# A change to a kernel

A Trainium2 kernel in Tile. Each change is traced through the code before it is run; then its result is given, and at the end why.

## The inputs

From the reference program:

~~~python
D_MODEL = 1024
BATCH = 1
SEQ = 512
DEPTH = 1
GRID_W = 64
CTX_LEN = 256
D_MIX = D_MODEL
D_POOL = D_MIX // 2
POOL_WINDOWS = (2, 4, 8, 16)
POOL_GW = D_POOL // len(POOL_WINDOWS)
D_ATTN = D_MIX - D_POOL
NA_HEADS = 8
NA_HEAD_DIM = D_ATTN // NA_HEADS
NA_KH_MAX = 8
NA_KW = 16
D_IN = D_POOL + 3 * D_ATTN
PEER_HEADS = 8
PEER_NKEYS = 128
PEER_N_EXPERTS = PEER_NKEYS * PEER_NKEYS
PEER_TOPK = 16
PEER_DKEY = 256
PEER_TOKEN_BLOCK = 128
N_MOD = 6
EPS = 1e-6
kernel_name = 'hybrid_pool_natten_peer_dit_layer'
_drawn_inputs = setup_inputs
def setup_inputs(seed: int = 0) -> dict:
    key = jax.random.key(seed)
    ks = jax.random.split(key, 18)
    f32 = jnp.float32
    D = D_MODEL
    def nrm(k, shape, s):
        return jax.random.normal(k, shape, f32) * s
    return {
        'x': nrm(ks[0], (BATCH, SEQ, D), 1.0),
        'c': nrm(ks[1], (BATCH, D), 1.0),
        'ctx': nrm(ks[2], (BATCH, CTX_LEN, D), 1.0),
        'c_ctx': nrm(ks[3], (D,), 1.0),
        'ada_w': nrm(ks[4], (DEPTH, D, N_MOD * D), 0.5 * D ** -0.5),
        'ada_b': nrm(ks[5], (DEPTH, N_MOD * D), 0.01),
        'norm1_g': 1.0 + nrm(ks[6], (DEPTH, D), 0.05),
        'w_in': nrm(ks[7], (DEPTH, D, D_IN), D ** -0.5),
        'pool_w': nrm(ks[8], (DEPTH, len(POOL_WINDOWS), POOL_GW, POOL_GW), POOL_GW ** -0.5),
        'pool_scale': 1.0 + nrm(ks[9], (DEPTH, D_POOL), 0.1),
        'na_rpb': nrm(ks[10], (DEPTH, NA_HEADS, 2 * NA_KH_MAX - 1, 2 * NA_KW - 1), 0.2),
        'w_out': nrm(ks[11], (DEPTH, D_MIX, D), D_MIX ** -0.5),
        'norm2_g': 1.0 + nrm(ks[12], (DEPTH, D), 0.05),
        'peer_wq': nrm(ks[13], (DEPTH, D, PEER_HEADS * PEER_DKEY), D ** -0.5),
        'peer_keys': nrm(ks[14], (DEPTH, PEER_HEADS, 2, PEER_NKEYS, PEER_DKEY // 2), (PEER_DKEY // 2) ** -0.5),
        'peer_u': nrm(ks[15], (DEPTH, PEER_N_EXPERTS, D), D ** -0.5),
        'peer_v': nrm(ks[16], (DEPTH, PEER_N_EXPERTS, D), 0.5),
        'final_g': 1.0 + nrm(ks[17], (D,), 0.05),
    }
def setup_inputs(seed=0):
    import zlib
    import numpy as np
    out = dict(_drawn_inputs(seed))
    spreads = {}
    factors = {'ctx': 2.667, 'ada_b': 4.277, 'norm1_g': 4.156, 'na_rpb': 8.0, 'norm2_g': 2.827}
    for name, (base, spread) in spreads.items():
        noise = np.random.default_rng([zlib.crc32(name.encode()), seed]).standard_normal(out[name].shape)
        drawn = base * np.exp(spread * noise) if base else spread * noise
        out[name] = jnp.asarray(drawn.astype(out[name].dtype))
    for name, factor in factors.items():
        out[name] = (out[name] * factor).astype(out[name].dtype)
    return out
~~~

## The kernel

This version passes the check below. Parts that the changes do not touch are left out, as marked.

~~~python
from contextlib import ExitStack
import concourse.bass as bass
import concourse.tile as tile
from concourse import mybir
F32 = mybir.dt.float32
F32R = mybir.dt.float32r
BF = mybir.dt.bfloat16
F16 = mybir.dt.float16
I32 = mybir.dt.int32
U32 = mybir.dt.uint32
AF = mybir.ActivationFunctionType
OP = mybir.AluOpType
AX = mybir.AxisListType
P = 128
D = 1024
KC = D // P
SEQ = 512
CTX = 256
H = 8
NK = 128
TOPK = 16
# ... lines 22 to 33 stand in the diff
GSCALE = 32768.0
WCH = 4
SIZES = [16 // (a + 1) for a in range(16)]
STARTS = [sum(SIZES[:a]) for a in range(16)]
NCAND = sum(SIZES)
WINDOWS = (2, 4, 8, 16)
def build(tc, A, out, taps=None):
    nc = tc.nc
    es = ExitStack()
    with es:
        _build(tc, nc, es, A, out, taps or {})
def _build(tc, nc, es, A, out, taps):
    PS = bass.MemoryType.PSUM
    persist = es.enter_context(tc.tile_pool(name="persist", bufs=1))
    stream = es.enter_context(tc.tile_pool(name="stream", bufs=1))
    dram = es.enter_context(tc.tile_pool(name="dram", bufs=1, space=bass.MemoryType.DRAM))
    ps1 = es.enter_context(tc.tile_pool(name="ps1", bufs=2, space=PS))
# ... lines 51 to 53 left out
    act = nc.scalar.activation
    def mm3(o, lh, ll, rh, rl, start, stop):
        nc.tensor.matmul(o, lh, rh, start=start, stop=False)
        nc.tensor.matmul(o, lh, rl, start=False, stop=False)
        nc.tensor.matmul(o, ll, rh, start=False, stop=stop)
    def split(x, hi, lo):
        act(hi, x, AF.Copy)
        nc.vector.tensor_sub(lo, x, hi.bitcast(F32))
    dma_engines = [nc.sync]
    def load_raw(src, eng=None):
# ... lines 64 to 73 stand in the diff
    nc.sync.dma_start(small, A["small"])
    g1T, g2T, psc, adab = small[:, 0:8], small[:, 8:16], small[:, 16:20], small[:, 20:68]
    edge, ccr, identf = small[:, 68:132], small[:, 132:148], small[:, 148:276]
    mhalf = persist.tile([P, 8], F32, name="mhalf")
    nc.vector.memset(mhalf, -0.5)
    xq = [persist.tile([P, D], F32, name=f"xq{t}") for t in range(4)]
    front = ExitStack()
    fp = front.enter_context(tc.tile_pool(name="front", bufs=1))
    psf = front.enter_context(tc.tile_pool(name="psf", bufs=2, space=PS))
    modT = fp.tile([P, 48, 2], F32, name="modT")
    cc = fp.tile([P, KC, 2], F32, name="cc")
    ccf = cc.rearrange("p k c -> p (k c)")
    et = fp.tile([P, 16], F32, name="et")
    act(et, ccr, AF.Exp, scale=-1.0)
# ... lines 88 to 90 left out
    ones = persist.tile([P, P], F32, name="ones")
    nc.vector.memset(ones, 1.0)
    def load_ada(c, kp):
        t = stream.tile([P, 2, D], F32, tag="raw", name="awr", bufs=3)
        nc.sync.dma_start(t, A["ada"][c, kp])
        return t
    def ada_dve(c, pool, tag, bufs):
        acc = pool.tile([P, D], F32, tag=tag, name="aacc", bufs=bufs)
        for kp in range(4):
            w = load_ada(c, kp)
            for j in range(2):
                k = 2 * kp + j
                if k == 0:
                    nc.vector.tensor_scalar(acc, w[:, j, :], cc[:, k, 0:1], None, op0=OP.mult)
                else:
                    nc.vector.scalar_tensor_tensor(acc, w[:, j, :], cc[:, k, 0:1], acc, op0=OP.mult, op1=OP.add)
        return acc
    def ada_col(c, acc):
        pt = ps1.tile([P, 512], F32, tag="p1", name="pcol")
        for k in range(KC):
            nc.tensor.matmul(pt[:, k:k + 1], acc[:, k * P:(k + 1) * P], ones[:, 0:1], start=True, stop=True)
        nc.vector.tensor_add(modT[:, 8 * c:8 * c + 8, 0], pt[:, 0:8], adab[:, 8 * c:8 * c + 8])
    def ada_row(c, acc, row, pool):
        for n in range(2):
            b = pool.tile([1, 512], F32, tag="pr" if pool is fp else "cand", name="brow", bufs=3 if pool is fp else 1)
            hs = slice(n * 512, (n + 1) * 512)
            nc.scalar.dma_start(b, A["ada_b"][c:c + 1, hs])
            nc.vector.tensor_add(acc[0:1, hs], acc[0:1, hs], b)
            pt = ps1.tile([P, 512], F32, tag="p1", name="prow")
            nc.tensor.matmul(pt, ones, acc[:, n * 512:(n + 1) * 512], start=True, stop=True)
            act(row[:, n * 512:(n + 1) * 512], pt, AF.Copy)
    ws = {}
    cxt = []
    def ld_x(t):
        nc.sync.dma_start(xq[t], A["x"][t * P:(t + 1) * P, :])
    def ld_c(t):
        c_ = fp.tile([P, D], F32, tag="cx", name="cx", bufs=2)
        nc.sync.dma_start(c_, A["ctx"][t * P:(t + 1) * P, :])
        cxt.append(c_)
    VNA = fp.tile([P, 6, 512], F32, name="vn")
    VN = [VNA[:, t, :] for t in range(6)]
    QZ = [fp.tile([P, 2, SEQ], F32, name=f"qz{j}") for j in range(4)]
    hhi = persist.tile([P, KC, SEQ], F32R, tag="hhi", name="hhi")
    hlo = persist.tile([P, KC, SEQ], F32R, tag="hlo", name="hlo")
# ... lines 135 to 140 left out
    for c, kp in ((0, 0), (1, 0), (0, 1), (1, 1), (0, 2), (0, 3), (1, 2)):
        if c == 0:
            ws[c, kp] = stream.tile([P, 2, D], F32, tag="wlo" if kp % 2 else "whi", name="aw0", bufs=2)
        else:
            ws[c, kp] = stream.tile([P, 2, D], F32, tag="raw", name="aw1", bufs=3)
        nc.sync.dma_start(ws[c, kp], A["ada"][c, kp])
    def rstd_of(x, pool):
        st = pool.tile([P, 2], F32, tag="st", name="st", bufs=4)
        scr = pool.tile([P, D], BF, tag="pool", name="sq", bufs=3)
        act(scr, x, AF.Square, accum_out=st[:, 0:1])
# ... lines 151 to 175 stand in the diff
        dg = fp.tile([P, 4, P], F32, tag="pr", name="dg", bufs=3)
        rs = [rstd_of(x, fp) for x in tiles]
        for t, r in enumerate(rs):
            nc.vector.tensor_scalar(dg[:, t, :], identf, r, None, op0=OP.mult)
        return dg
    def raw_T(tiles, dg, raw_of, runs, ks):
        for k in ks:
            pt = psf.tile([P, 512], F32, tag="TOS"[k % 3], name="pT")
            for t, x in enumerate(tiles):
                nc.tensor.matmul(pt[:, t * P:(t + 1) * P], x[:, k * P:(k + 1) * P], dg[:, t, :], start=True, stop=True)
            for dst, src in runs:
                if len(tiles) == 4:
                    act(dst(raw_of(k)), src(pt), AF.Copy)
                else:
                    nc.vector.tensor_copy(dst(raw_of(k)), src(pt))
    def modulate(raw_of, e, hi, lo):
        for k in range(KC):
            r = raw_of(k)
            act(r, r, AF.Identity, bias=modT[:, k, e:e + 1], scale=am1[:, k, e:e + 1])
            nc.vector.tensor_copy(hi[:, k, :], r)
            nc.vector.tensor_sub(lo[:, k, :], r, hi[:, k, :].bitcast(F32))
    craw = VNA[:, 0:4, :].rearrange("p a (b c) -> p (a b) c", c=CTX)
    c_of = lambda k: craw[:, k, :]
    x_of = lambda k: QZ[k // 2][:, k % 2, :]
    xruns = [(lambda t: t[:, 64:448], lambda p: p[:, 0:384]),
             (edges, lambda p: p[:, 384:512].rearrange("p (a c) -> p a c", c=64))]
    dgc = diag(cxt)
    raw_T(cxt, dgc, c_of, [(lambda t: t, lambda p: p[:, :CTX])], range(KC))
    dgx = diag(xq)
    acc0 = fp.tile([P, 2, D], F32, tag="m8", name="aacc2", bufs=2)
    pts = [ps1.tile([P, 512], F32, tag="p1", name="pada") for _ in range(2)]
    def ada0(kp, e):
        for j in range(2):
            k = 2 * kp + j
            if k == 0:
                nc.vector.tensor_scalar(acc0[:, e, :], ws[0, kp][:, j, :], cc[:, k, e:e + 1], None, op0=OP.mult)
            else:
                nc.vector.scalar_tensor_tensor(acc0[:, e, :], ws[0, kp][:, j, :], cc[:, k, e:e + 1], acc0[:, e, :],
                                               op0=OP.mult, op1=OP.add)
# ... lines 215 to 220 left out
    def mod_col(e):
        pt = psf.tile([P, 512], F32, tag="TO"[e], name="pcol2")
        for k in range(KC):
            nc.tensor.matmul(pt[:, k:k + 1], acc0[:, e, k * P:(k + 1) * P], ones[:, 0:1], start=True, stop=True)
        return lambda: nc.vector.tensor_add(modT[:, 0:8, e], pt[:, 0:8], adab[:, 0:8])
    raw_T(xq, dgx, x_of, xruns, range(0, 4))
# ... lines 227 to 229 left out
    w_raw = load_raw(A["w_in"][4])
    ws[1, 3] = fp.tile([P, 2, D], F32, tag="m8", name="aw1", bufs=2)
    for e in range(2):
        nc.sync.dma_start(ws[1, 3][:, e, :], A["ada"][1, 3][:, e, :])
    raw_T(xq, dgx, x_of, xruns, range(4, 6))
# ... lines 235 to 237 left out
    raw_T(xq, dgx, x_of, xruns, range(6, 8))
# ... lines 239 to 242 left out
    w_first = load_split(None, w_raw)
    ada1(3)
    mod_col(0)()
    rows = [fp.tile([2, 512], F32, tag="pr", name="arow", bufs=3) for _ in range(2)]
    pt = psf.tile([P, 512], F32, tag="O", name="pada2")
    act(rows[0], pts[0][0:2, :], AF.Copy)
    nc.vector.tensor_copy(rows[1], pts[1][0:2, :])
    for k in range(KC):
        nc.tensor.transpose(pt[:, 2 * k:2 * k + 2], rows[k // 4][:, (k % 4) * P:(k % 4 + 1) * P], identf[0:2, 0:2])
    nc.vector.tensor_add(modT[:, 8:16, :], pt[:, 0:16].rearrange("p (a c) -> p a c", c=2),
                         adab[:, 8:16][:, :, None].to_broadcast([P, 8, 2]))
    am1 = fp.tile([P, KC, 2], F32, name="am1")
    nc.vector.scalar_tensor_tensor(am1, modT[:, 8:16, :], 1.0, g1T[:, :, None].to_broadcast([P, KC, 2]),
                                   op0=OP.add, op1=OP.mult)
    mod1 = mod_col(1)
    chi = fp.tile([P, KC, CTX], F32R, tag="m8", name="chi", bufs=2)
    clo = fp.tile([P, KC, CTX], F32R, tag="m8", name="clo", bufs=2)
    modulate(x_of, 0, hhi, hlo)
    mod1()
    w_next = load_split(A["w_in"][5])
    modulate(c_of, 1, chi, clo)
    KT = [fp.tile([P, SEQ + CTX], F32, name=f"kT{j}") for j in range(4)]
    for j in range(4):
        nc.vector.memset(QZ[j][64:128, 0, :], 0.0)
        nc.vector.memset(QZ[j][0:64, 1, :], 0.0)
    xps = []
    g1row = persist.tile([P, D], F32, tag="row", name="g1row")
# ... lines 270 to 276 stand in the diff
            for n in range(2):
                hs = slice(n * 512, (n + 1) * 512)
                b = fp.tile([1, 512], F32, tag="pr", name="brow5", bufs=3)
                nc.sync.dma_start(b, A["ada_b"][5:6, hs])
                pt = ps1.tile([P, 512], F32, tag="p1", name="prow5")
                nc.tensor.matmul(pt[0:1, :], ones[:, 0:1], acc[:, hs], start=True, stop=True)
                nc.vector.tensor_add(b, b, pt[0:1, :])
                nc.sync.dma_start(g2_dram[:, hs], b)
        else:
            ada_col(c, acc)
# ... lines 287 to 340 stand in the diff
        nc.scalar.dma_start(pw, A["pool_w"][g])
        s = fp.tile([P, 528], F32, tag="pool", name="pl", bufs=3)
        nc.vector.tensor_add(s[:, 1:528], x[:, 0:527], x[:, 1:528])
        lo_, hi_ = 1, 528
        step = 1
        while step * 2 < w:
            s2 = fp.tile([P, 528], F32, tag="pool", name="pl", bufs=3)
            a, b = lo_ + step, hi_ - step
            nc.vector.tensor_add(s2[:, a:b], s[:, a - step:b - step], s[:, a + step:b + step])
            s, lo_, hi_, step = s2, a, b, step * 2
        hw = w // 2
        nc.vector.tensor_mul(s[:, 8:8 + hw], s[:, 8:8 + hw], edge[:, g * 16:g * 16 + hw])
        nc.vector.tensor_mul(s[:, 520 - hw:520], s[:, 520 - hw:520], edge[:, g * 16 + 8:g * 16 + 8 + hw])
        po = fp.tile([P, 512], F32, tag="pool", name="po", bufs=3)
        sv = s[:, 8:520].rearrange("p (r c) -> p c r", c=64)
        xv = x[:, 8:520].rearrange("p (r c) -> p c r", c=64)
        pv = po.rearrange("p (c r) -> p c r", r=8)
        for d0, s0, n in ((0, 8, 48), (48, 0, 8), (56, 56, 8)):
            nc.vector.scalar_tensor_tensor(pv[:, d0:d0 + n, :], sv[:, s0:s0 + n, :], 1.0 / w, xv[:, s0:s0 + n, :],
# ... lines 360 to 369 stand in the diff
    def ld_bias(n):
        if n < len(steps):
            b, h = steps[n]
            if b in (0, 3):
                nc.sync.dma_start(BIA[:, h, :], A["bias"][h, b // 3])
                act(BIA[:, h, :], BIA[:, h, :], AF.Copy, scale=-1.0)
    sums, ops = {}, {}
    def scores(b, h):
        kt, qs = KT[h // 2], QZ[h // 2][:, h % 2, b * P:(b + 1) * P]
        sp = psf.tile([P, 512], F32, tag="S", name="ps")
        if b < 3:
            nc.tensor.matmul(sp[:, 0:256], qs, kt[:, b * P:b * P + 256], start=True, stop=True)
            kb = [b, b + 1, 4, 5]
        else:
            nc.tensor.matmul(sp[:, 0:128], qs, kt[:, 0:P], start=True, stop=True)
            nc.tensor.matmul(sp[:, 128:256], qs, kt[:, 384:512], start=True, stop=True)
            kb = [0, 3, 4, 5]
        nc.tensor.matmul(sp[:, 256:512], qs, kt[:, SEQ:SEQ + CTX], start=True, stop=True)
        if h == 0:
            sums[b] = fp.tile([P, 2, H], F32, tag="sums", name="sums", bufs=2)
        pr = fp.tile([P, 512], F32, tag="pr", name="pr", bufs=3)
        st = fp.tile([P, 1], F32, tag="ast", name="ast", bufs=6)
        halves = lambda z: z.rearrange("p (a n) -> p a n", n=256)
        nc.vector.tensor_tensor_reduce(halves(pr), halves(sp), BIA[:, h::H - h, :], op0=OP.add, op1=OP.min,
# ... lines 394 to 399 stand in the diff
            nc.tensor.transpose(tp[:, j * P:(j + 1) * P], pr[:, j * P:(j + 1) * P], identf)
        pT = fp.tile([P, 528], F32, tag="pool", name="pT", bufs=3)[:, :512]
        act(pT, tp, AF.Copy)
        return b, h, pT, kb
    def values(b, h, pT, kb):
        if h == 0:
            ops[b] = psf.tile([P, 512], F32, tag="O", name="op")
        hs = slice(h * 64, (h + 1) * 64)
        for j in range(4):
            nc.tensor.matmul(ops[b][:, hs], pT[:, j * P:(j + 1) * P], VN[kb[j]][:, hs], start=j == 0, stop=j == 3)
    def normalise(b):
        nc.vector.reciprocal(sums[b][:, 1, :], sums[b][:, 0, :])
        ob = fp.tile([P, 528], F32, tag="xp", name="ob", bufs=4)[:, :512]
        heads = lambda z: z.rearrange("p (h d) -> p h d", d=64)
        nc.vector.tensor_mul(heads(ob), heads(ops[b]), sums[b][:, 1, :, None].to_broadcast([P, H, 64]))
        return ob
    def mix(b, ob):
        pt = ps1.tile([P, 512], F32, tag="p1", name="pmix")
        for j in range(4):
            nc.tensor.transpose(pt[:, j * P:(j + 1) * P], ob[:, j * P:(j + 1) * P], identf)
        dst = slice(b * P, (b + 1) * P)
        src = pt.rearrange("p (k q) -> p k q", q=P)
        act(mixh[:, 4:8, dst], src, AF.Copy)
        nc.vector.tensor_sub(mixl[:, 4:8, dst], src, mixh[:, 4:8, dst].bitcast(F32))
# ... lines 424 to 430 stand in the diff
        pt = ps1.tile([P, 512], F32, tag="p1", name="po")
        for k in range(KC):
            mm3(pt[:, :256], mixh[:, k, ts_], mixl[:, k, ts_],
                whi[:, k, :], wlo[:, k, :], k == 0, k == KC - 1)
# ... lines 435 to 452 stand in the diff
            q2.append(turn(*q1.pop(0)))
        if len(q2) > 1 or (n >= NS4 and q2):
            b, h, pT, kb = q2.pop(0)
            values(b, h, pT, kb)
            if h == H - 1:
                q3.append((b, n, normalise(b)))
        if q3 and (n > q3[0][1] or n >= NS4):
            b, _, ob = q3.pop(0)
            mix(b, ob)
# ... lines 462 to 469 stand in the diff
        tap(f"x1_{t}", xq[t])
    srcs = [A["wq"][n] for n in range(8)] + [A["u4"][n] for n in range(NK // 2)]
    raws, parts = {}, {}
    def ld(n):
        if n < len(srcs):
            raws[n] = load_raw(srcs[n])
    def sp_hi(n):
        if n < len(srcs):
            hi = stream.tile([P, KC, 256], F32R, tag="whi", name="whi", bufs=2)
            act(hi, raws[n], AF.Copy)
            parts[n] = [hi, None]
    def sp_lo(n):
        if n < len(srcs):
            lo = stream.tile([P, KC, 256], F32R, tag="wlo", name="wlo", bufs=2)
            nc.vector.tensor_sub(lo, raws.pop(n), parts[n][0].bitcast(F32))
            parts[n][1] = lo
    for n in range(3):
        ld(n)
    sp_hi(0)
    sp_lo(0)
# ... lines 490 to 501 stand in the diff
    ctx_manual = es.enter_context(tc.manual_schedule())
    w_dram = dram.tile([NTB, P, NK, TW], F32, name="w_dram")
    a_dram = dram.tile([NAHEAD // 2, P, 2, TD], F32, name="a_dram")
    def prod(n, half, cols):
        whi, wlo = parts[n]
        cs = slice(half * P, half * P + P)
        pt = ps1.tile([P, 512], F32, tag="p1", name="pa")
        for k in range(KC):
            mm3(pt[:, :cols], whi[:, k, cs], wlo[:, k, cs], hhi[:, k, :cols], hlo[:, k, :cols], k == 0, k == KC - 1)
        return pt
    route = ExitStack()
    kp = route.enter_context(tc.tile_pool(name="route", bufs=1))
    psk = route.enter_context(tc.tile_pool(name="psk", bufs=2, space=PS))
    rank = kp.tile([P, 32], F32, name="rank")
    nc.sync.dma_start(rank, A["rank"])
# ... lines 517 to 522 left out
    TBS = (3, 0, 1, 2)
# ... lines 524 to 526 left out
    def wq_unit(hp):
        if hp % 2 == 0:
            keyt[hp // 2] = qp.tile([P, 2, NK], F32, tag="keys", name="keys", bufs=4)
            nc.sync.dma_start(keyt[hp // 2], A["keys"][:, hp:hp + 2, :])
        pt = prod(hp // 2, hp % 2, SEQ)
        qts[hp] = qp.tile([P, SEQ], F32, tag="qT", name="pqT", bufs=8)
        act(qts[hp], pt, AF.Copy)
# ... lines 534 to 544 left out
    def topk_unit(q, t):
        sp = psk.tile([P, 512], F32, tag="S", name="psc")
        for j in range(4):
            hp = 4 * q + j
            nc.tensor.matmul(sp[:, j * P:(j + 1) * P], qts[hp][:, t * P:(t + 1) * P], keyt[hp // 2][:, hp % 2, :],
                             start=True, stop=True)
        sc = qp.tile([P, 4, NK], F32, tag="sc", name="sc", bufs=2)
        act(sc, sp.rearrange("p (a n) -> p a n", n=NK), AF.Copy)
        top16([(SV[t][:, 4 * q + j, :], SI[t][:, 4 * q + j, :], sc[:, j, :]) for j in range(4)])
    state = dict(ahead=0, pair=None)
    def ahead_unit():
        i = state["ahead"]
        if i >= NAHEAD:
            return
        state["ahead"] += 1
        n, e = divmod(i, 2)
        if e == 0:
            sp_lo(8 + n + 1)
            ld(8 + n + 4)
            state["pair"] = late.tile([P, 2, TD], F32, tag="a2", name="apair", bufs=2)
        pt = prod(8 + n, e, TD)
        act(state["pair"][:, e, :], pt[:, :TD], AF.Gelu)
        if e == 1:
            nc.scalar.dma_start(a_dram[n], state["pair"])
            if i < NAHEAD - 1:
                sp_hi(8 + n + 2)
    ld(3)
    sp_hi(1)
    for u in range(20):
        if u < 16:
            if u % 2 == 0:
                sp_lo(u // 2 + 1)
                ld(u // 2 + 4)
            wq_unit(u)
            if u % 2 == 1:
# ... lines 580 to 590 stand in the diff
    nc.gpsimd.iota(iota, pattern=[[2, NK // 2], [1, 2]], base=0, channel_multiplier=0,
                   allow_small_or_imprecise_dtypes=True)
    ED = persist.tile([P, P], I32, name="eD")
    GD = persist.tile([P, P], F32, name="gD")
    slots = {}
    post = []
    BUFS = {"cand": 1, "sib": 1, "dsi": 1, "jN": 1, "iN": 1, "posb": 1, "bN": 1}
    TAGS = {"geb": ("ohi", 1), "prd": ("G", 4)}
    def new_route(name, shape, dt):
        tag, bufs = TAGS.get(name, (name, BUFS.get(name, 2)))
        return wp_.tile(shape, dt, tag=tag, name=name, bufs=bufs)
    def decode(t, new):
        sv4 = SV[t].rearrange("p (h s) k -> p h s k", s=2)
        cand = new("cand", [P, H, NCAND], F32)
        for a in range(8):
            n = SIZES[a]
            nc.vector.tensor_add(cand[:, :, STARTS[a]:STARTS[a] + n],
                                 sv4[:, :, 0, a:a + 1].to_broadcast([P, H, n]), sv4[:, :, 1, 0:n])
        nc.vector.tensor_add(cand[:, :, STARTS[8]:], sv4[:, :, 0, 8:16],
                             sv4[:, :, 1, 0:1].to_broadcast([P, H, 8]))
        tv = new("tv", [P, H, 16], F32)
        pos = new("pos", [P, H, 16], U32)
        rows = [(tv[:, h, :], pos[:, h, :], cand[:, h, :]) for h in range(H)]
# ... lines 614 to 617 left out
        ge = new("ge", [P, H, 16], F32)
        gs = new("gs", [P, H], F32)
        nc.vector.tensor_sub(ge, tv, tv[:, :, 0:1].to_broadcast([P, H, 16]))
        act(ge, ge, AF.Exp)
        yield 0.3
        NS = H * 16
# ... lines 624 to 626 left out
        for s_ in range(2):
            nc.vector.tensor_copy(sib[:, s_].rearrange("p (k h) -> p k h", h=H), si4[:, s_])
        dsi = new("dsi", [P, 2, NS, 2], F16)
        nc.vector.tensor_copy(dsi[:, :, 0:H], sib[:, :, 0:H][:, :, :, None].to_broadcast([P, 2, H, 2]))
        nc.vector.tensor_sub(dsi[:, :, H:], sib[:, :, H:][:, :, :, None].to_broadcast([P, 2, NS - H, 2]),
                             sib[:, :, :NS - H][:, :, :, None].to_broadcast([P, 2, NS - H, 2]))
# ... lines 633 to 639 left out
        gebd, prdd = (z.rearrange("p r (h a x) -> p (r h) a x", h=H, x=2) for z in (geb, prd))
        def at_least(x, m):
            nc.vector.tensor_tensor(gebr, x.rearrange("p (a x) -> p a x", x=2)[:, None].to_broadcast(BR),
                                    rankp[:, m][:, :, None, :].to_broadcast(BR), op=OP.is_ge)
        def tree(dst):
            n = 8
            while n > 1:
                nc.vector.tensor_add(prd[:, 0:n], prd[:, 0:n], prd[:, n:2 * n])
                n //= 2
            nc.vector.tensor_add(dst, prd[:, 0], prd[:, 1])
# ... lines 650 to 653 left out
        nc.vector.tensor_reduce(gs, ge, AX.X, OP.add)
        nc.vector.reciprocal(gs, gs)
        gate = GD.rearrange("p (h k) -> p h k", k=16) if t == 3 else ge
        nc.vector.tensor_mul(gate, ge, gs[:, :, None].to_broadcast([P, H, 16]))
# ... lines 658 to 667 left out
        if t == 3:
            nc.vector.scalar_tensor_tensor(ED, iN, float(NK), jN, op0=OP.mult, op1=OP.add)
# ... lines 670 to 674 left out
        post.append([2, lambda: transposed(t, iN, jN, flat(gate), new)])
    def transposed(t, iN, jN, gate, new):
        tp = psk.tile([P, 512], F32, tag="S", name="ptr")
        for j, z in enumerate((iN, jN, gate)):
            nc.tensor.transpose(tp[:, j * P:(j + 1) * P], z, identf)
        PAIR = [P, P, 2]
        sl = kp.tile([P, 4, P, 2], F16, name=f"sl{t}")
        for m in range(2):
            act(sl[:, m], tp[:, m * P:(m + 1) * P][:, :, None].to_broadcast(PAIR), AF.Copy)
        gT = new("gT", [P, P], F32)
        act(gT, tp[:, 256:384], AF.Copy, scale=GSCALE)
        act(sl[:, 2], gT[:, :, None].to_broadcast(PAIR), AF.Copy)
        slots[t] = sl
        post.append([1, lambda: nc.vector.tensor_sub(sl[:, 3], gT[:, :, None].to_broadcast(PAIR), sl[:, 2])])
# ... lines 689 to 691 left out
    def wbatch_dve(t, tb):
        sl = slots[t]
        def bc(m):
            return sl[:, m, tb * TB:(tb + 1) * TB, :][:, :, None, :].to_broadcast(BSH)
        ohi = wp_.tile(BSH, F16, tag="ohi", name="ohi", bufs=1)
        ohj = wp_.tile(BSH, F16, tag="ohj", name="ohj", bufs=2)
        nc.vector.tensor_tensor(ohi, iotab, bc(0), op=OP.is_equal)
        nc.vector.tensor_tensor(ohj, iotab, bc(1), op=OP.is_equal)
        G = []
        for m in range(2):
            gm = wp_.tile(BSH, F16, tag="G", name="gm", bufs=4)
            nc.vector.tensor_mul(gm, ohi, bc(2 + m))
            G.append(gm)
        return t, tb, ohj, G
    def wbatch_pe(t, tb, ohj, G):
        w, b = divmod(tb * TB, TW)
# ... lines 708 to 711 left out
        for q in range(TB // 4):
# ... lines 713 to 718 left out
            act(stg[:, :, o0:o0 + 4], wp.rearrange("p t i -> p i t"), AF.Copy, scale=1.0 / GSCALE)
        if b + TB == TW:
            nc.scalar.dma_start(w_dram[t * (P // TW) + w], stg)
    def wphase():
        pend = None
        for t in (0, 1, 2):
            for tb in range(P // TB):
                nxt = wbatch_dve(t, tb)
                if pend is not None:
                    wbatch_pe(*pend)
                pend = nxt
# ... lines 730 to 739 stand in the diff
                z[0] -= 1
                if z[0] == 0:
                    post.remove(z)
                    z[1]()
    for t in (0, 1, 2):
        for cost in decode(t, new_route):
            pace(cost / UNIT_DVE)
    g2row = late.tile([P, D], F32, name="g2row")
    for _ in wphase():
        pace(UNIT_W)
    assert not post
    while state["ahead"] < NAHEAD:
        ahead_unit()
    route.close()
    mp = es.enter_context(tc.tile_pool(name="mainp", bufs=1))
    psa = es.enter_context(tc.tile_pool(name="psa", bufs=1, space=PS))
    acc = [[psa.tile([P, 512], F32, name=f"acc{t}_{c}") for c in range(2)] for t in range(TD // P)]
    accD = mp.tile([P, D], F32, name="accD")
    dots = persist.tile([P, P], F32, name="dots")
# ... lines 759 to 761 left out
    def g_issue(m):
        if m < len(gops):
            kind, s = gops[m]
            r = mp.tile([P, D], F32, tag="gr", name="gr", bufs=4)
            grows[m] = r
            nc.gpsimd.indirect_dma_start(out=r, out_offset=None, in_=A[kind],
                                         in_offset=bass.IndirectOffsetOnAxis(ap=ED[:, s:s + 1], axis=0))
    def g_use(m):
        kind, s = gops[m]
        r = grows.pop(m)
        if kind == "u":
            nc.vector.scalar_tensor_tensor(r, r, 1.0, h2D, op0=OP.mult, op1=OP.mult, accum_out=dots[:, s:s + 1])
            if s % 16 == 15:
                c = slice(s - 15, s + 1)
                act(wD[:, c], dots[:, c], AF.Gelu)
                nc.vector.tensor_mul(wD[:, c], wD[:, c], GD[:, c])
        else:
            nc.vector.scalar_tensor_tensor(accD, r, wD[:, s:s + 1], accD, op0=OP.mult, op1=OP.add)
    na, nf = NAHEAD // WCH, (NK - NAHEAD) // WCH
    order = [na, na + 1]
    ia = 0
    for f in range(2, nf):
        while ia < na and ia * (nf - 1) < (f - 1) * na:
            order.append(ia)
            ia += 1
        order.append(na + f)
# ... lines 788 to 791 left out
    for x in range(-1, NK):
        if x + 3 < NK and seq[x + 3] >= NAHEAD and seq[x + 3] % 2 == 0:
            loads.append(("u", seq[x + 3] // 2))
        if 0 <= x + 1 < NK and seq[x + 1] % 2 == 1:
            loads.append(("v", seq[x + 1] // 2))
# ... lines 797 to 799 left out
    for k, l in enumerate(loads):
# ... lines 801 to 804 left out
    def issue(k):
# ... lines 806 to 810 left out
        if ring[k] == 0:
            r = stream.tile([P, KC * 256], F32, tag="raw", name="raw", bufs=3)
# ... lines 813 to 817 left out
        else:
            r = r.rearrange("p (a d) -> p a d", d=D)
            nc.sync.dma_start(r, A["v"][2 * n * P:(2 * n + 2) * P, :].rearrange("(a p) d -> p a d", p=P))
# ... lines 821 to 826 left out
    alist = [i // 2 for i in seq if i < NAHEAD and i % 2 == 0]
    aidx = [0]
    def load_a():
        if aidx[0] < len(alist):
            n = alist[aidx[0]]
            aidx[0] += 1
            ap_ = late.tile([P, 2, TD], F32, tag="a2", name="apair2", bufs=2)
# ... lines 834 to 842 left out
    def m_u(x):
        if x < NK and seq[x] >= NAHEAD and seq[x] % 2 == 0:
            n = seq[x] // 2
            if parts[8 + n][1] is None:
                sp_lo(8 + n)
                consumed("u", n)
    def m_uh(x):
        if x < NK and seq[x] >= NAHEAD and seq[x] % 2 == 0 and 8 + seq[x] // 2 not in parts:
            sp_hi(8 + seq[x] // 2)
    def m_a(x):
        if x < NK and seq[x] >= NAHEAD:
# ... lines 854 to 857 left out
    def m_vh(x):
        if x < NK:
            vh = mp.tile([P, D], F32R, tag="vh", name="vh", bufs=3)
            act(vh, vrs[seq[x]], AF.Copy)
            vs[seq[x]] = [vh, None]
    def m_vl(x):
        if x < NK:
            i = seq[x]
            vl = mp.tile([P, D], F32R, tag="vl", name="vl", bufs=3)
# ... lines 867 to 870 left out
    def m_wa(x):
        if x < NK:
# ... lines 873 to 876 left out
            act(wah, avals[i], AF.Copy)
# ... lines 878 to 886 left out
    def m_c(x, tbs, cols=(0, 1)):
        wah, wal = was[seq[x]]
        vh, vl = vs[seq[x]]
        for t in tbs:
            ts_ = slice(t * P, (t + 1) * P)
            for c in cols:
                cs = slice(c * 512, (c + 1) * 512)
# ... lines 894 to 896 left out
    def fin_g():
        nc.sync.dma_start(g2row, bass.AP(tensor=g2_dram.tensor, offset=g2_dram.offset, ap=[[0, P], [1, D]]))
        fgrow.append(stream.tile([P, KC * 256], F32, tag="raw", name="fgrow", bufs=3)[:, :D])
        nc.sync.dma_start(fgrow[0], bass.AP(tensor=A["fg"].tensor, offset=A["fg"].offset, ap=[[0, P], [1, D]]))
    def fin_y(t, c):
        if c == 0:
            fin[t] = (mp.tile([P, D], F32, tag="gr", name="y", bufs=4), mp.tile([P, 4], F32, tag="fst", name="fst", bufs=4))
        y, st = fin[t]
        cs = slice(c * 512, (c + 1) * 512)
        nc.vector.tensor_mul(y[:, cs], accD[:, cs] if t == 3 else acc[t][c], g2row[:, cs])
        nc.vector.tensor_add(y[:, cs], y[:, cs], xq[t][:, cs])
        scr = mp.tile([P, 512], F32, tag="wt", name="sq", bufs=2)
        act(scr, y[:, cs], AF.Square, accum_out=st[:, c:c + 1])
    def fin_z(t, c):
        y, st = fin[t]
        cs = slice(c * 512, (c + 1) * 512)
# ... lines 913 to 915 left out
    def fin_o(t):
        y, st = fin[t]
        nc.vector.scalar_tensor_tensor(st[:, 2:3], st[:, 1:2], 1.0 / D, st[:, 2:3], op0=OP.mult, op1=OP.add)
        nc.gpsimd.tensor_tensor(st[:, 3:4], st[:, 2:3], mhalf[:, 0:1], op=OP.pow)
        for c in range(2):
            cs = slice(c * 512, (c + 1) * 512)
# ... lines 922 to 955 left out
    for _ in range(2):
# ... lines 957 to 1017 left out
def _layout(inp):
# ... lines 1019 to 1030 left out
    bias = np.full((H, 2, P, 256), NEG, f)
# ... lines 1032 to 1076 left out
def make(arrays, taps=()):
    import concourse.bacc as _bacc
    nc = _bacc.Bacc("TRN2", target_bir_lowering=False, num_devices=1)
    A = {k: nc.dram_tensor("in_" + k, v.shape, mybir.dt.from_np(v.dtype), kind="ExternalInput").ap()
         for k, v in arrays.items()}
    out = nc.dram_tensor("out_0", (SEQ, D), F32, kind="ExternalOutput").ap()
    T = {k: nc.dram_tensor(k, s, dt, kind="ExternalOutput").ap() for k, s, dt in taps}
# ... lines 1084 to 1096 left out
~~~

## The check

Each version is built for the chip and then run in the instruction-level simulator with its race detector on. The run must end, and the outputs must be finite and agree with the reference within bounds. A version can fail by a data race, a semaphore race, a deadlock, NaN or inf, wrong values, a read of memory that it has not written, or a refusal by the build. The simulator fills memory that was never written with NaN and refuses most reads of bytes that still belong to an earlier tile. Tile gives a tile its slot at its first write; tiles of one tag take their slots in the order in which the code first writes them, while other ready work may be reordered; a deadlock over slots is found when the kernel is built.

## Change 1, to the kernel above

~~~diff
--- before.py
+++ after.py
@@ -22,12 +22,12 @@
 EPS = 1e-6
 NEG = -1e30
 TD = 384
-NAHEAD = 52
-UNIT_DVE = 3.02
-UNIT_W = 1.02
+NAHEAD = 56
+UNIT_DVE = 2.85
+UNIT_W = 1.05
+HOLD = 2
 GF, GA = 2, 1
 GX = 5
-N5 = 17
 TW = 32
 NTB = TD // TW
 TB = 16
@@ -64,10 +64,10 @@
         t = stream.tile([P, KC, 256], F32, tag="raw", name="raw", bufs=3)
         (eng or nc.sync).dma_start(t, src)
         return t
-    def load_split(src, t=None):
+    def load_split(src, t=None, pool=None):
         t = t or load_raw(src)
-        hi = stream.tile([P, KC, 256], F32R, tag="whi", name="whi", bufs=2)
-        lo = stream.tile([P, KC, 256], F32R, tag="wlo", name="wlo", bufs=2)
+        hi = (pool or stream).tile([P, KC, 256], F32R, tag="m8" if pool else "whi", name="whi", bufs=2)
+        lo = (pool or stream).tile([P, KC, 256], F32R, tag="m8" if pool else "wlo", name="wlo", bufs=2)
         split(t, hi, lo)
         return hi, lo
     small = persist.tile([P, 276], F32, name="small")
@@ -151,25 +151,6 @@
         nc.vector.tensor_scalar(st[:, 1:2], st[:, 0:1], 1.0 / D, EPS, op0=OP.mult, op1=OP.add)
         nc.gpsimd.tensor_tensor(st[:, 0:1], st[:, 1:2], mhalf[:, 0:1], op=OP.pow)
         return st[:, 0:1]
-    def norm_T(tiles, a_of, b_of, hi, lo, runs, pool, pst, keep=None):
-        n = len(tiles)
-        dg = pool.tile([P, 4, P], F32, tag="pr", name="dg", bufs=3)
-        for t, x in enumerate(tiles):
-            r = rstd_of(x, pool)
-            nc.vector.tensor_scalar(dg[:, t, :], identf, r, None, op0=OP.mult)
-        for k in range(KC):
-            pt = pst.tile([P, 512], F32, tag="T", name="pT")
-            for t in range(n):
-                nc.tensor.matmul(pt[:, t * P:(t + 1) * P], tiles[t][:, k * P:(k + 1) * P], dg[:, t, :],
-                                 start=True, stop=True)
-            tmp = pool.tile([P, 512], F32, tag="pr", name="htmp", bufs=3)
-            for dst, src in runs:
-                act(dst(tmp), src(pt), AF.Identity, bias=b_of(k), scale=a_of(k))
-            w = n * P
-            nc.vector.tensor_copy(hi[:, k, :w], tmp[:, :w])
-            nc.vector.tensor_sub(lo[:, k, :w], tmp[:, :w], hi[:, k, :w].bitcast(F32))
-            if keep is not None:
-                keep(k, tmp)
     def edges(t):
         return t.rearrange("p (a c) -> p a c", c=64)[:, ::7, :]
     def diag(tiles):
@@ -270,7 +251,7 @@
     a2 = persist.tile([P, KC], F32, name="a2")
     g2_dram = dram.tile([1, D], F32, name="g2_dram")
     def ada_more(c):
-        acc = ada_dve(c, fp, "m8", 2)
+        acc = ada_dve(c, fp, "cx", 2)
         if c == 2:
             ada_row(2, acc, g1row, fp)
         elif c == 5:
@@ -287,54 +268,12 @@
         if c == 4:
             nc.vector.tensor_scalar_add(a2, modT[:, 32:40, 0], 1.0)
             nc.vector.tensor_mul(a2, a2, g2T)
+    ADA_AT = {6: 2, 7: 3, 1: 4, 3: 5}
     def order_kj(g):
         if g == 4:
             return [(k, j) for k in range(KC) for j in range(2)]
         return [(k, j) for j in range(2) for k in range(KC)]
-    for g in (4, 5, 6, 7, 2, 3, 0, 1):
-        whi, wlo = {4: w_first, 5: w_next}.get(g) or load_split(A["w_in"][g])
-        if g in (3, 0, 1):
-            ada_more({3: 2, 0: 3, 1: 4}[g])
-        sec, half = divmod(g, 2)
-        if sec == 3:
-            for t in range(6):
-                pt = psf.tile([P, 512], F32, tag="S", name="pz")
-                sh, sl = (hhi, hlo) if t < 4 else (chi, clo)
-                c0 = (t if t < 4 else t - 4) * P
-                for k in range(KC):
-                    mm3(pt[:, :256], sh[:, k, c0:c0 + P], sl[:, k, c0:c0 + P], whi[:, k, :], wlo[:, k, :],
-                        k == 0, k == KC - 1)
-                act(VN[t][:, half * 256:half * 256 + 256], pt[:, :256], AF.Copy)
-            continue
-        pzs = [psf.tile([P, 512], F32, tag="S", name="pz") for _ in range(2)]
-        for k, j in order_kj(g):
-            cs = slice(j * P, (j + 1) * P)
-            mm3(pzs[j], whi[:, k, cs], wlo[:, k, cs], hhi[:, k, :], hlo[:, k, :], k == 0, k == KC - 1)
-        if g == 4:
-            start.close()
-        for j in range(2):
-            jj = half * 2 + j
-            cs = slice(j * P, (j + 1) * P)
-            pt = pzs[j]
-            if sec == 2:
-                act(KT[jj][:, :SEQ], pt, AF.Copy)
-                pc = psf.tile([P, 512], F32, tag="O", name="pz2")
-                for k in range(KC):
-                    mm3(pc[:, :CTX], whi[:, k, cs], wlo[:, k, cs], chi[:, k, :], clo[:, k, :], k == 0, k == KC - 1)
-                act(KT[jj][:, SEQ:], pc[:, :CTX], AF.Copy)
-            elif sec == 1:
-                for e in range(2):
-                    r = slice(e * 64, e * 64 + 64)
-                    act(QZ[jj][r, e, 0:384], pt[r, 64:448], AF.Copy, scale=-0.125)
-                    act(QZ[jj][r, e, 384:512].rearrange("p (a c) -> p a c", c=64), edges(pt[r, :]), AF.Copy, scale=-0.125)
-            else:
-                xp = fp.tile([P, 528], F32, tag="xp", name="xp", bufs=4)
-                nc.vector.memset(xp[:, 0:8], 0.0)
-                nc.vector.memset(xp[:, 520:528], 0.0)
-                act(xp[:, 8:520].rearrange("p (r c) -> p r c", c=64), pt.rearrange("p (c r) -> p r c", r=8), AF.Copy)
-                xps.append(xp)
-    mixh = persist.tile([P, KC, SEQ], F32R, tag="hhi", name="mixh")
-    mixl = persist.tile([P, KC, SEQ], F32R, tag="hlo", name="mixl")
+    pooled = []
     def pooling(g, x):
         w = WINDOWS[g]
         pw = fp.tile([P, P], F32, tag="pw", name="pw", bufs=2)
@@ -360,10 +299,9 @@
                                            op0=OP.mult, op1=OP.subtract)
         pt = ps1.tile([P, 512], F32, tag="p1", name="pp")
         nc.tensor.matmul(pt, pw, po, start=True, stop=True)
-        ps_ = fp.tile([P, 512], F32, tag="pool", name="psd", bufs=3)
-        act(ps_, pt, AF.Copy, scale=psc[:, g:g + 1])
-        nc.vector.tensor_copy(mixh[:, g, :], ps_)
-        nc.vector.tensor_sub(mixl[:, g, :], ps_, mixh[:, g, :].bitcast(F32))
+        if not pooled:
+            pooled.append(fp.tile([P, 4, 512], F32, tag="m8", name="psd", bufs=2))
+        act(pooled[0][:, g, :], pt, AF.Copy, scale=psc[:, g:g + 1])
     BIA = fp.tile([P, H + 1, 256], F32, name="bias")
     nc.vector.memset(BIA[:, H, :], 0.0)
     steps = [(b, h) for b in range(4) for h in range(H)]
@@ -394,6 +332,65 @@
                                        scale=1.0, scalar=3.0e38, accum_out=st)
         act(pr, pr, AF.Exp, bias=st, scale=-1.0, accum_out=sums[b][:, 0, h:h + 1])
         return b, h, pr, kb
+    q1 = []
+    def to_qz(jj, pt):
+        for e in range(2):
+            r = slice(e * 64, e * 64 + 64)
+            act(QZ[jj][r, e, 0:384], pt[r, 64:448], AF.Copy, scale=-0.125)
+            act(QZ[jj][r, e, 384:512].rearrange("p (a c) -> p a c", c=64), edges(pt[r, :]), AF.Copy, scale=-0.125)
+    def early_scores():
+        for n in range(H):
+            ld_bias(n)
+        for n in range(2):
+            q1.append(scores(*steps[n]))
+    for g in (4, 5, 6, 7, 0, 1, 2, 3):
+        whi, wlo = {4: w_first, 5: w_next}.get(g) or load_split(A["w_in"][g])
+        if g in ADA_AT:
+            ada_more(ADA_AT[g])
+        sec, half = divmod(g, 2)
+        if sec == 3:
+            for t in range(6):
+                pt = psf.tile([P, 512], F32, tag="S", name="pz")
+                sh, sl = (hhi, hlo) if t < 4 else (chi, clo)
+                c0 = (t if t < 4 else t - 4) * P
+                for k in range(KC):
+                    mm3(pt[:, :256], sh[:, k, c0:c0 + P], sl[:, k, c0:c0 + P], whi[:, k, :], wlo[:, k, :],
+                        k == 0, k == KC - 1)
+                act(VN[t][:, half * 256:half * 256 + 256], pt[:, :256], AF.Copy)
+            continue
+        pzs = [psf.tile([P, 512], F32, tag="T" if g == 3 and j else "S", name="pz") for j in range(2)]
+        for k, j in order_kj(g):
+            cs = slice(j * P, (j + 1) * P)
+            if g == 3 and j == 1 and k == 0:
+                to_qz(2, pzs[0])
+                early_scores()
+            mm3(pzs[j], whi[:, k, cs], wlo[:, k, cs], hhi[:, k, :], hlo[:, k, :], k == 0, k == KC - 1)
+        if g == 4:
+            start.close()
+        for j in range(2):
+            jj = half * 2 + j
+            cs = slice(j * P, (j + 1) * P)
+            pt = pzs[j]
+            if sec == 2:
+                act(KT[jj][:, :SEQ], pt, AF.Copy)
+                pc = psf.tile([P, 512], F32, tag="O", name="pz2")
+                for k in range(KC):
+                    mm3(pc[:, :CTX], whi[:, k, cs], wlo[:, k, cs], chi[:, k, :], clo[:, k, :], k == 0, k == KC - 1)
+                act(KT[jj][:, SEQ:], pc[:, :CTX], AF.Copy)
+            elif sec == 1:
+                if jj != 2:
+                    to_qz(jj, pt)
+            else:
+                xp = fp.tile([P, 528], F32, tag="xp", name="xp", bufs=4)
+                nc.vector.memset(xp[:, 0:8], 0.0)
+                nc.vector.memset(xp[:, 520:528], 0.0)
+                act(xp[:, 8:520].rearrange("p (r c) -> p r c", c=64), pt.rearrange("p (c r) -> p r c", r=8), AF.Copy)
+                xps.append(xp)
+                pooling(jj, xp)
+    mixh = persist.tile([P, KC, SEQ], F32R, tag="hhi", name="mixh")
+    mixl = persist.tile([P, KC, SEQ], F32R, tag="hlo", name="mixl")
+    act(mixh[:, 0:4, :], pooled[0], AF.Copy)
+    nc.vector.tensor_sub(mixl[:, 0:4, :], pooled[0], mixh[:, 0:4, :].bitcast(F32))
     def turn(b, h, pr, kb):
         tp = psf.tile([P, 512], F32, tag="T", name="tp")
         for j in range(4):
@@ -424,7 +421,7 @@
     wout = {}
     def out_unit(g, t):
         if g not in wout:
-            wout[g] = load_split(A["w_out"][g])
+            wout[g] = load_split(A["w_out"][g], pool=fp if g == 2 else None)
         whi, wlo = wout[g]
         cs = slice(g * 256, (g + 1) * 256)
         ts_ = slice(t * P, (t + 1) * P)
@@ -435,18 +432,13 @@
         tmp = fp.tile([P, 256], F32, tag="otmp", name="otmp", bufs=1)
         nc.vector.tensor_mul(tmp, pt[:, :256], g1row[:, cs])
         nc.vector.tensor_add(xq[t][:, cs], xq[t][:, cs], tmp)
-    for n in range(H):
-        ld_bias(n)
-    q1, q2, q3 = [], [], []
-    units = {20: (0, 0), 23: (0, 1), 26: (1, 0), 29: (1, 1), 31: (0, 2), 33: (1, 2)}
+    q2, q3 = [], []
+    units = {15: (0, 0), 19: (1, 0), 22: (0, 1), 25: (2, 0), 28: (1, 1), 31: (0, 2), 33: (2, 1), 34: (1, 2), 35: (2, 2)}
     NS4 = len(steps)
     for n in range(NS4 + 5):
-        if n in (2, 6, 10, 14):
-            pooling((n - 2) // 4, xps[(n - 2) // 4])
-        if n == N5:
-            ada_more(5)
         if n < NS4:
-            q1.append(scores(*steps[n]))
+            if n >= 2:
+                q1.append(scores(*steps[n]))
             if n >= 2 * H:
                 ld_bias(n + H)
         if len(q1) > 2 or (n >= NS4 and q1):
@@ -462,8 +454,8 @@
         if n in units:
             out_unit(*units[n])
     assert not (q1 or q2 or q3)
-    for g in range(4):
-        for t in range(4):
+    for t in range(4):
+        for g in range(4):
             if (g, t) not in units.values():
                 out_unit(g, t)
     for t in range(4):
@@ -490,12 +482,41 @@
     hhi = persist.tile([P, KC, SEQ], F32R, tag="hhi", name="h2hi")
     hlo = persist.tile([P, KC, SEQ], F32R, tag="hlo", name="h2lo")
     h2D = persist.tile([P, D], F32, tag="row", name="h2D")
-    def keepD(k, tmp):
-        pt = psf.tile([P, 512], F32, tag="O", name="pD")
+    dg2 = fp.tile([P, 4, P], F32, tag="pr", name="dg2", bufs=3)
+    def scale2(t):
+        st = fp.tile([P, 4], F32, tag="st2", name="st2", bufs=4)
+        scr = fp.tile([P, D], BF, tag="pool", name="sq2", bufs=3)
+        act(scr[:, :768], xq[t][:, :768], AF.Square, accum_out=st[:, 0:1])
+        act(scr[:, 768:], xq[t][:, 768:], AF.Square, accum_out=st[:, 1:2])
+        nc.vector.tensor_scalar(st[:, 2:3], st[:, 0:1], 1.0 / D, EPS, op0=OP.mult, op1=OP.add)
+        nc.vector.scalar_tensor_tensor(st[:, 2:3], st[:, 1:2], 1.0 / D, st[:, 2:3], op0=OP.mult, op1=OP.add)
+        nc.gpsimd.tensor_tensor(st[:, 3:4], st[:, 2:3], mhalf[:, 0:1], op=OP.pow)
+        nc.vector.tensor_scalar(dg2[:, t, :], identf, st[:, 3:4], None, op0=OP.mult)
+    def turn2(k, ts):
+        for t in ts:
+            nc.tensor.matmul(pts2[k][:, t * P:(t + 1) * P], xq[t][:, k * P:(k + 1) * P], dg2[:, t, :],
+                             start=True, stop=True)
+    def ready2(k):
+        tmp = fp.tile([P, 512], F32, tag="pr", name="htmp", bufs=3)
+        act(tmp, pts2[k], AF.Identity, bias=modT[:, 24 + k, 0:1], scale=a2[:, k:k + 1])
+        nc.vector.tensor_copy(hhi[:, k, :], tmp)
+        nc.vector.tensor_sub(hlo[:, k, :], tmp, hhi[:, k, :].bitcast(F32))
+        pt = ps1.tile([P, 512], F32, tag="p1", name="pD")
         nc.tensor.transpose(pt[:, 0:P], tmp[:, 384:512], identf)
         act(h2D[:, k * P:(k + 1) * P], pt[:, 0:P], AF.Copy)
-    norm_T(xq, lambda k: a2[:, k:k + 1], lambda k: modT[:, 24 + k, 0:1], hhi, hlo,
-           [(lambda t: t, lambda p: p)], fp, psf, keepD)
+    for t in range(4):
+        scale2(t)
+    pts2 = {}
+    for k in range(6):
+        pts2[k] = psf.tile([P, 512], F32, tag="TSO"[k % 3], name="pT")
+        turn2(k, (0, 1, 2))
+    for k in range(KC):
+        if k < 6:
+            turn2(k, (3,))
+        else:
+            pts2[k] = psf.tile([P, 512], F32, tag="TSO"[k % 3], name="pT")
+            turn2(k, range(4))
+        ready2(k)
     tap("h2D", h2D)
     front.close()
     late = es.enter_context(tc.tile_pool(name="late", bufs=1))
@@ -580,11 +601,11 @@
                 sp_hi(u // 2 + 2)
         else:
             ahead_unit()
+        if u >= 4:
+            topk_unit((u - 4) // 4, TBS[(u - 4) % 4])
         if u == 19:
             ahead_unit()
             ahead_unit()
-        if u >= 4:
-            topk_unit((u - 4) // 4, TBS[(u - 4) % 4])
     score.close()
     wp_ = route.enter_context(tc.tile_pool(name="wbuild", bufs=1))
     iota = wp_.tile([P, NK // 2, 2], F16, name="iota")
@@ -730,10 +751,10 @@
                 yield
         wbatch_pe(*pend)
         yield
-    credit = [0.4]
+    credit = [0.0]
     def pace(units):
         credit[0] += units
-        while credit[0] >= 1 and state["ahead"] < NAHEAD:
+        while credit[0] >= 1 and state["ahead"] < NAHEAD - HOLD:
             credit[0] -= 1
             ahead_unit()
             for z in post[:]:
~~~

### Trace

1. Hunks in order.
- Constants: NAHEAD 52→56, UNIT_DVE 2.85, UNIT_W 1.05, new HOLD 2, N5 removed. Touches a_dram, pace, order.
- load_split: optional pool, which puts hi and lo on tag m8 in fp.
- norm_T removed.
- ada_more: acc moves from m8 to cx (bufs 2).
- The w_in loop moves below scores, order 4,5,6,7,0,1,2,3; ADA_AT; pooling inside it; early_scores; psf tags S, T, O.
- pooling writes pooled[0] ([P,4,512], m8), not mixh/mixl.
- out_unit: g==2 splits on m8.
- Attention loop: new units, scores from n≥2; leftover units with t outer.
- Second norm: scale2, turn2, ready2; tags pr, st2, pool, T/S/O, p1.
- topk_unit comes before the two extra ahead_units at u==19.
- credit 0.0; pace stops at NAHEAD−HOLD.

2. Tag cx. Does acc fit, and do slots free? acc is [P,D] F32, the size of the ctx tiles. Those two are last read in raw_T(cxt). The acc order is c=2 (g=6), 3 (g=7), 4 (g=1), 5 (g=3), each read inside its own ada_more. No cycle arises. ada_more(5) reads cc, which lives in fp, still open.

3. Tag m8, two slots, write order: acc0, ws[1,3], chi, clo, pooled[0], whi2, wlo2. pooled[0] is first written at g=0, j=0. It needs chi's slot; chi's last read is the V matmul at g=7, t=5, earlier in the code. whi2 at n=25 takes clo's slot. wlo2 needs pooled's slot, released by `act(mixh[:, 0:4, :], pooled[0], ...)` and the tensor_sub, both before the attention loop. All are 8 KiB per partition: 4·512·4 = 8192 = 8·256·4. pooled[:, 0..3] is written by jj=0,1 (g=0) and jj=2,3 (g=1) before the read.

4. Tags hhi/hlo, one slot. mixh's first write needs the last hhi read, the mm3 of g=3, j=1, k=7. Does that mm3 depend on anything behind mixh? It needs whi3/wlo3 and the T tile. Neither depends on mixh. h2hi needs the last out_unit, which precedes ready2.

5. PSUM at g=3. pzs[0] is S, pzs[1] is T. order_kj(3) runs j=0 for k=0..7, then at (k=0, j=1) to_qz(2) reads pzs[0] complete. scores(0,0) takes the other S slot; scores(0,1) takes pzs[0]'s slot after to_qz(2). pzs[1] accumulates in its own T tile, so the `start=True` score matmuls touch other banks. The score reads: h=0,1 use KT[0] (g=4) and QZ[0], written by to_qz(0) at g=2; its zero halves come from the earlier memsets. BIA[:, 0..7] comes from ld_bias(0..7), BIA[:, H] from the memset placed above the loop. to_qz coverage: jj=0,1 at g=2, jj=2 early, jj=3 after `if jj != 2`. All four are written once.

6. Tag pr, three slots. ada_more(5) at g=3 writes two brow5 tiles before the loop over k; both are released by their DMAs. Then pr0 and pr1 are held. At n=0, 1, q1 has length 2, no turn. At n=2, pr2 takes the third slot and length 3 triggers turn(0). At n=3, pr3 needs pr0's slot, freed by turn(0). Three live tiles, three slots. The first turn's tp takes the second T slot while pzs[1] drains.

7. Are the units late enough for mix? turn of step s runs at n=s+2. values(s) runs when q2 holds two, at n=s+3. Block 0: h=7 is s=7, values at n=10, mix at 11. Block 1: s=15, n=18, mix at 19. Block 2: s=23, n=26, mix at 27. Block 3: n=31 turns 29 and values 28; n=32 turns 30, values 29; n=33 turns 31, values 30; n=34 values 31, and `n >= NS4` lets mix(3) run at 34. Units: t=0 at 15, 19, 25; t=1 at 22, 28, 33; t=2 at 31, 34, 35. Each follows its mix. ob takes xp slots, all released by pooling.

8. whi/wlo, two slots. wout0 and wout1 hold both; wout2 is on m8. Leftovers in order: (3,0), (3,1), (3,2), (0,3), (1,3), (2,3), (3,3). (3,0) calls load_split for g=3 on whi/wlo. whi writes in order: wout0, wout1, wout3. wout3's hi needs a slot held by wout0 or wout1. Their last reads are (0,3) and (1,3), which the code now writes after (3,0).

9. Can (0,3) be run ahead of (3,0)? Reordering of ready work is possible unless a tag order forbids it. Each out_unit writes `pt` on p1 (ps1, bufs 2) and `tmp` on otmp (bufs 1). Tiles of one tag are first written in code order. The first write of (3,0)'s pt is `mm3(..., whi[:, 0, :], wlo[:, 0, :], ...)`, reading wout3's hi. (0,3)'s pt comes later on tag p1, so its first write follows (3,0)'s. The chain: `act(hi, x, AF.Copy)` for wout3 needs wout0's or wout1's slot; that slot is released after (0,3)'s or (1,3)'s mm3; those mm3 first-write p1 tiles ordered after (3,0)'s pt; (3,0)'s pt needs wout3's hi. Is either older slot free sooner? wout0's uses: (0,0), (0,1), (0,2), (0,3). wout1's: (1,0), (1,1), (1,2), (1,3). Both end in the t=3 leftovers. m8 serves only `g == 2`. The cycle is closed. In the old g-outer order, (0,3) and (1,3) came before the g=2 load, which is why two slots sufficed there. The p1 order alone makes the cycle; otmp with one slot repeats it.

10. Second norm, briefly. dg2 takes one pr slot, htmp rotates in two. PSUM T,S,O,T,S,O fill six slots for k=0..5; k=6 (T) needs pts2[0], freed by ready2(0); k=7 (S) needs pts2[1]. Each matmul has start and stop on its own 128 columns; the Trainium skill page "PSUM — Partial Sum Buffer" states that first_mm clears bits, not data, so the t=3 write leaves t=0..2 intact. st: 768 + 256 columns summed, /D, + EPS, power −0.5 on GpSimd in SBUF. modT[:,24..31] comes from c=3, a2 from c=4.

11. Pacing. Before decode, ahead is 6 (u=16..19 plus two). post entries count down only inside pace. The decode costs are in left-out lines, so their total cannot be formed. wphase yields 3·8+1 = 25 times, 26.25 units. Reaching the cap of 54 with entries pending would need about 48 units before the last decode ends; `assert not post` cannot be judged further. NAHEAD/WCH = 14 and (128−56)/4 = 18 divide evenly; a_dram has 28 pairs. Lines 788–791 are left out.

12. Weighing. The fault of steps 8–9 holds on every schedule: wout3's hi tile needs a whi slot that only (0,3) or (1,3) can free, and their p1 tiles are ordered behind (3,0)'s. A slot deadlock is found at build time, before any simulator fault. A failed assert in step 11 is only possible and rests on unseen lines. The forecast is a deadlock over whi slots.

Verdict before the run: it deadlocks (chance of passing: 7 in 100).

### Result

The version deadlocked.

~~~text
DeadlockException: Deadlock detected!
Tile whi_2307 (needed by I-2309, InstActivation from kernel.py::60) is waiting for a slot of tag 'whi' (without tag= or offset=, a tile's tag is its name) of pool 'stream' (bufs=2); all of that tag's slots are held by whi_1665, whi_1791.
Tile raw_2511 (needed by I-2512, InstDMACopy from kernel.py::65) is waiting for a slot of tag 'raw' (without tag= or offset=, a tile's tag is its name) of pool 'stream' (bufs=3); all of that tag's slots are held by raw_2305, raw_2507, raw_2509.
If the tiles on a line above must be live at the same time, raise bufs= for their tag or give some of them another tag.
  line 1112, in kernel: nc = make(arrays)
  line 1105, in make: with tile.TileContext(nc) as tc:
~~~

## Trying a fix

Steps 8 and 9 found this: whi_2307 is the hi tile of `wout[3]`, and whi_1665 and whi_1791 are those of `wout[0]` and `wout[1]`. The raw_2511 line follows from it. A repair must place one older weight's last unit before (3, 0); slot 36 offers that.

~~~diff
--- before.py
+++ after.py
@@ -434,5 +434,5 @@
         nc.vector.tensor_add(xq[t][:, cs], xq[t][:, cs], tmp)
     q2, q3 = [], []
-    units = {15: (0, 0), 19: (1, 0), 22: (0, 1), 25: (2, 0), 28: (1, 1), 31: (0, 2), 33: (2, 1), 34: (1, 2), 35: (2, 2)}
+    units = {15: (0, 0), 19: (1, 0), 22: (0, 1), 25: (2, 0), 28: (1, 1), 31: (0, 2), 33: (2, 1), 34: (1, 2), 35: (2, 2), 36: (0, 3)}
     NS4 = len(steps)
     for n in range(NS4 + 5):
~~~

The loop reaches n = 36, and `mix(3)` runs at 34, so (0, 3) has its inputs. It ends the use of `wout[0]` and frees one whi and one wlo slot before (3, 0). The leftover loop skips it and keeps t outer; (1, 3) later frees the slot for `sp_hi(0)`. No tile is added. The remaining risk is a fault that the deadlock hid, such as values after the new second norm; a pass is likelier. Chance of passing: 80 in 100.

The patched version passed the check.

The pass confirms that freeing one older weight before (3, 0) opens the cycle; it was not run on a chip. The patch cures the fault and keeps t outermost for the six leftovers. It gives up a little: (3, 0), (3, 1) and (3, 2), which complete the first three token blocks, now queue behind (0, 3) on `p1`. Putting (0, 3) first in the leftover loop would serve equally. The word "must" before the run is too strict: the message itself names a larger `bufs=` or another tag as ways out, and neither was tried here.

## Why change 1 failed

The deciding rule comes from the check's statement: tiles of one tag are first written in code order, so a unit that could free a slot cannot pass an earlier unit of tag `p1` that waits for that slot. Before the change, the g-outer leftover loop protected these lines: it ran (0, 3) and (1, 3), the last units of the two weights already loaded, before the weight of g = 2 was loaded.

On a chip. The build stops while the instructions are being ordered, so no program exists and nothing reaches a chip.

The trace in hindsight. Steps 8 and 9 decided it; the leftover order recounts as given. Step 9 is wrong in the clause that `otmp` with one slot repeats the cycle: `tmp` is first written by the `tensor_mul` that follows the unit's `mm3` calls, so the order on `otmp` alone does not put the `mm3` reads of (0, 3) or (1, 3), which free the `whi` slots, behind (3, 0). Step 11 rested on left-out lines for the decode costs and left `assert not post` open; the patched version keeps the same pacing lines and was built, so that assert holds. It also keeps the lines of steps 2 to 6 and 10, and adds one entry to the units of step 7; its pass settles these for the check only.

To carry over. When a change reorders loops that load weights lazily into a tag with few slots, list each tile's first write and last read in the new order. Check that no new tile is written while all slots still have readers later in the code that stand behind a use of that new tile on a shared tag such as `p1`.
